# A change to a kernel

A Trainium2 kernel in raw Bass. Each change is traced through the code before it is run; then its result is given, and at the end why.

## The inputs

From the reference program:

~~~python
D_MODEL = 2048
BATCH = 1
SEQ = 256
DEPTH = 1
DEC_BATCH = 8
DEC_SEQ = 1
PAST_LEN = 2048
PAGE_SIZE = 128
A_GROUPS = 8
A_GROUP_DIM = D_MODEL // 16
A_WIDTH = A_GROUPS * A_GROUP_DIM
CHUNK = 128
B_HEADS = 8
B_HEAD_K = 128
B_HEAD_V = D_MODEL // 16
B_KW = B_HEADS * B_HEAD_K
B_VW = B_HEADS * B_HEAD_V
HGRN_CHUNK = 64
N_EXPERTS = 16
N_EXPERT_GROUPS = 4
EXPERTS_PER_GROUP = N_EXPERTS // N_EXPERT_GROUPS
TOP_K = 2
D_FF = D_MODEL // 2
ALPHA = (2.0 * DEPTH) ** 0.25
BETA = (8.0 * DEPTH) ** -0.25
LN_EPS = 1e-5
IN_COLS = 2 * A_WIDTH + 2 * B_KW + 2 * B_VW + 2 * D_MODEL
kernel_name = "hybrid_sgu_hgrn2_grouped_moe_deepnorm_step"
_drawn_inputs = setup_inputs
def setup_inputs(seed: int = 0) -> dict:
    key = jax.random.key(seed)
    ks = jax.random.split(key, 24)
    f32 = jnp.float32
    def nrm(k, shape, scale):
        return scale * jax.random.normal(k, shape, f32)
    return {
        "x_prompt": nrm(ks[0], (BATCH, SEQ, D_MODEL), 1.0),
        "x_sample": nrm(ks[1], (DEC_BATCH, DEC_SEQ, D_MODEL), 1.0),
        "state_hgrn": nrm(ks[2], (DEPTH, DEC_BATCH, B_HEADS, B_HEAD_K, B_HEAD_V), 0.5),
        "w_in": nrm(ks[3], (DEPTH, D_MODEL, IN_COLS), D_MODEL ** -0.5),
        "sgu_ln_g": 1.0 + nrm(ks[4], (DEPTH, A_WIDTH), 0.02),
        "sgu_ln_b": nrm(ks[5], (DEPTH, A_WIDTH), 0.02),
        "w_s": nrm(ks[6], (DEPTH, A_GROUPS, CHUNK, CHUNK), CHUNK ** -0.5),
        "b_s": 1.0 + nrm(ks[7], (DEPTH, A_GROUPS, CHUNK), 0.1),
        "lb_logits": nrm(ks[8], (DEPTH, B_KW), 0.5),
        "hgrn_norm_g": 1.0 + nrm(ks[9], (DEPTH, B_VW), 0.02),
        "w_out_a": nrm(ks[10], (DEPTH, A_WIDTH, D_MODEL), BETA * A_WIDTH ** -0.5),
        "w_out_b": nrm(ks[11], (DEPTH, B_VW, D_MODEL), BETA * B_VW ** -0.5),
        "w_o": nrm(ks[12], (DEPTH, D_MODEL, D_MODEL), BETA * D_MODEL ** -0.5),
        "ln1_g": 1.0 + nrm(ks[13], (DEPTH, D_MODEL), 0.02),
        "ln1_b": nrm(ks[14], (DEPTH, D_MODEL), 0.02),
        "router_w": nrm(ks[15], (D_MODEL, N_EXPERTS), D_MODEL ** -0.5),
        "router_b": nrm(ks[16], (N_EXPERTS,), 0.01),
        "w_gate": nrm(ks[17], (DEPTH, N_EXPERTS, D_MODEL, D_FF), D_MODEL ** -0.5),
        "w_up": nrm(ks[18], (DEPTH, N_EXPERTS, D_MODEL, D_FF), D_MODEL ** -0.5),
        "w_down": nrm(ks[19], (DEPTH, N_EXPERTS, D_FF, D_MODEL), BETA * D_FF ** -0.5),
        "ln2_g": 1.0 + nrm(ks[20], (DEPTH, D_MODEL), 0.02),
        "ln2_b": nrm(ks[21], (DEPTH, D_MODEL), 0.02),
    }
def setup_inputs(seed=0):
    import zlib
    import numpy as np
    out = dict(_drawn_inputs(seed))
    spreads = {}
    factors = {'sgu_ln_g': 22.142,
     'sgu_ln_b': 21.312,
     'hgrn_norm_g': 23.339,
     'ln2_g': 23.55,
     'ln2_b': 22.71,
     'router_b': 2.805,
     'b_s': 4.107}
    for name, (base, spread) in spreads.items():
        noise = np.random.default_rng([zlib.crc32(name.encode()), seed]).standard_normal(out[name].shape)
        drawn = base * np.exp(spread * noise) if base else spread * noise
        out[name] = __import__('jax').numpy.asarray(drawn.astype(out[name].dtype))
    for name, factor in factors.items():
        out[name] = (out[name] * factor).astype(out[name].dtype)
    return out
~~~

## The kernel

This version passes the check below. Parts that the changes do not touch are left out, as marked.

~~~python
from contextlib import ExitStack
import numpy as np
import concourse.bass as bass
from concourse import mybir
F32 = mybir.dt.float32
F32R = mybir.dt.float32r
I32 = mybir.dt.int32
ALU = mybir.AluOpType
ACT = mybir.ActivationFunctionType
AX = mybir.AxisListType
P = 128
D = 2048
NP_ = 256
NS = 8
T = NP_ + NS
KD = D // P
H = 8
W = H * P
FF = D // 2
E = 16
EG = 4
G4 = E // EG
CAP = 64
NOV = (2 * T) // CAP
NOVP = NOV // 2
NPAIR = E // 2
NITEM = E + NOV + 2
ALPHA = 2.0 ** 0.25
EPS = 1e-5
SLOT = 4096
FAR = 8192.0
TINY = 1e-30
GROUPS = [("f", 24, 8), ("q", 16, 8), ("i", 32, 8), ("v", 8, 8), ("g", 40, 8), ("u", 0, 8), ("ga", 48, 16), ("gb", 64, 16)]
N_IN = 80
N_OUT = 32
Q_OUT = N_OUT // 2
QUANTA = N_IN + Q_OUT + KD
QW = KD * P
UNITS = 24
W_FREE = 0
ONCE = 10
UNIT_ORDER = [(0, p, q) for p in (0, 1) for q in range(4)] + [(1, 0, 0)] + [(0, 2, q) for q in range(4)] + [(1, p, q) for p in range(3) for q in range(4) if (p, q) != (0, 0)]
LEVELS = 8
N_SC = 9
WARM_UP = 15
CUTS = (0, 2, 4, 6, 8, 10, 13, 16)
CHUNKS = len(CUTS) - 1
KEEP_WARM = 20
FIRST = 3
def start_of(name):
    n = 0
    for g, _, k in GROUPS:
        if g == name:
            return n
        n += k
    raise KeyError(name)
TILE_COL = [first + j for _, first, tiles in GROUPS for j in range(tiles)]
def tiles_done(q):
    return q + 1 if q < N_IN else N_IN + 2 * (q - N_IN + 1) if q < N_IN + Q_OUT else q + 1 + Q_OUT
def build(nc, x_t, w_in, ws_t, w00, b_s, lng, lnb, lbl, normg, state, woa, wob, wo, ln1g, ln1b, rw, rb,
          wg, wu, wd, ln2g, ln2b, y, st_p, st_s, v_s):
    with ExitStack() as ctx:
        def sem(name):
            return ctx.enter_context(nc.semaphore(name))
        HT = H * T
        where = [16512]
        def place(name, shape):
            words = int(np.prod(shape[1:]))
            t = nc.alloc_sbuf_tensor_at(name, shape, F32, offset=where[0])
            at_byte = where[0]
            where[0] += (words * 4 + 31) // 32 * 32
            return t, at_byte
        def parts(name, shape, at_byte):
            return nc.alloc_sbuf_tensor_at(name, shape, F32R, offset=at_byte)
# ... lines 75 to 81 left out
        def ring_slot(s):
            return low[:, s, :] if s < 4 else high[:, s - 4, :]
        def by_block(slot):
            return slot.rearrange("p (k n) -> p k n", k=8)
        def slot_of(m):
            return (m + 1) % 8
        def first_slot(m):
            return 2 if m == 8 else (m + 3) % 8
# ... lines 90 to 95 left out
        def hi_of(q):
            if FIRST <= q < FIRST + 2:
                return w_early[q - FIRST][:, :]
            return w_hi[q % 3 if q < N_IN + Q_OUT else q % 2]
# ... lines 100 to 103 left out
        def raw_of(q):
            return raw_early if q == FIRST + 1 else raw_w[q % 4]
        def lo_of(q):
            return lo_early[:, :] if q == FIRST + 1 else w_lo[q % 4][:, :]
        def chunk(buf, c):
            return buf.rearrange("p (k n) -> p k n", k=KD)[:, CUTS[c]:CUTS[c + 1], :]
        def chunk_of(buf, q, c):
            return buf[:, CUTS[c]:CUTS[c + 1], P * q:P * q + P]
        def raw_count(q):
            return q // 4 + (1 if q % 4 >= FIRST else 0)
# ... lines 114 to 118 left out
        def fm(region, at, tiles):
            return region[:, at:at + tiles * T].rearrange("p (k t) -> p k t", t=T)
# ... lines 121 to 144 left out
        v_dram = nc.dram_tensor("sample_v", [H, NS, P], F32, kind="Internal").ap()
# ... lines 146 to 148 left out
        def natural(tt, rows, c):
            return x1[rows, tt, 512 * c:512 * c + 512].rearrange("t (w p) -> t p w", w=4)
        def by_four(bank):
            return bank.rearrange("t (p w) -> t w p", w=4)
        def in_four(out):
            return out.rearrange("t (w p) -> t w p", w=4)
# ... lines 155 to 162 left out
        hid_out = hid.rearrange("s (b w f) -> s b w f", b=2, w=2)
        def by_two(bank):
            return bank.rearrange("s (b f w) -> s b w f", b=2, w=2)
        hidt = xtf[:, 512:1024].rearrange("p (j f s) -> p j f s", j=4, f=2)
        ob = xtf[:, 1024:1024 + D]
# ... lines 168 to 171 left out
        ident, _ = place("ident", [P, P])
        ones, _ = place("ones", [P, P])
        before = reg_qg[:, 2 * D:2 * D + P]
        quarter = before
        small, _ = place("small", [P, 648])
        at = [0]
        def take(n):
            a = at[0]
            at[0] += n
            return small[:, a:a + n]
# ... lines 182 to 208 left out
        def rtake(n):
            a = rat[0]
            rat[0] += n
            return rt[:, a:a + n]
        def t3(n=E):
            return rtake(3 * n).rearrange("p (a e) -> p a e", a=3)
# ... lines 215 to 235 left out
        def halves(buf, h, side):
            return buf[:, :, 0:NP_].rearrange("p k (b w x) -> p k b w x", w=2, x=h)[:, :, :, side, :]
        def packed(h, side):
            if h < 32:
                return halves(z, h, side)
            return z[:, :, P * side:P * side + P].rearrange("p k (b x) -> p k b x", x=h)
        def total(buf, h, side):
            return halves(buf, h, side)[:, :, :, h - 1:h].broadcast_to([P, H, NP_ // (2 * h), h])
        psum = [ctx.enter_context(nc.psum_tensor(f"bank{b}", [P, 512], F32)) for b in range(8)]
        x_in = [sem(f"x_in{q}") for q in range(CHUNKS - 1)]; side_in = sem("side_in"); par_in = sem("par_in"); ws_ready = sem("ws_ready"); ln1_in = sem("ln1_in"); router_in = sem("router_in")
        landed = [sem(f"landed{s}") for s in range(8)]
        w_used = sem("w_used"); once_in = {7: sem("once_in7"), 9: sem("once_in9")}
# ... lines 248 to 269 left out
        silu = sem("silu"); hid_ready = sem("hid_ready"); hid_tr = sem("hid_tr"); hid_ev = sem("hid_ev")
        ob_act = sem("ob_act"); ob_dve = sem("ob_dve"); weighted = sem("weighted"); pick_tr = sem("pick_tr"); pick_ev = sem("pick_ev")
        sc_mm = sem("sc_mm"); sc_ev = sem("sc_ev")
        rows_in = sem("rows_in"); gain_mm = sem("gain_mm"); gain_ev = sem("gain_ev"); xg_ready = sem("xg_ready"); shift_ready = sem("shift_ready"); shift_mm = sem("shift_mm"); shift_ev = sem("shift_ev"); rank_two = sem("rank_two"); ya_ready = sem("ya_ready"); ln2q_in = sem("ln2q_in"); quarter_ready = sem("quarter_ready"); s_part = sem("s_part"); s_avg = sem("s_avg"); lob_act = sem("lob_act"); lob_dve = sem("lob_dve"); again = sem("again"); y_ready = sem("y_ready"); ys_ready = sem("ys_ready"); y_out = sem("y_out")
        zeroed = sem("zeroed"); dve_chain = sem("dve_chain")
        I0, V0, U0, GA0, GB0 = (start_of(s) for s in ("i", "v", "u", "ga", "gb"))
        DIAG_AT, I_TR_AT, V_TR_AT = I0 + 1, (I0 + 5, V0), (V0 + 4, V0 + 8)
        LEVEL_AT = [I0 + 4, V0 + 1, V0 + 5, V0 + 10, V0 + 15, V0 + 18, V0 + 21, V0 + 24]
        KFIN_AT, STATE_AT = GA0 + 2, GA0 + 4
        SAMPLE_AT = STATE_AT + 1
        PROD_AT = SAMPLE_AT + 2
        OUT_AT = PROD_AT + 2
        assert PROD_AT + H <= GB0
        SGU_AT = OUT_AT + H - 1
        NORM_AT = SGU_AT + 4
        SUMS_AT = 8
        Y_AT = NORM_AT + 6
        block = ctx.enter_context(nc.Block())
        @block.sync
        def _(sp):
# ... lines 290 to 292 left out
            def weights(experts, m):
                a, part, q = UNIT_ORDER[m]
                rows = (FF if part == 2 else D) // 4
                return (wg, wu, wd)[part][experts[a], q * rows:(q + 1) * rows, :].rearrange("(p k) n -> p (k n)", p=P)
            def first_unit(m):
                sp.dma_start(ring_slot(first_slot(m)), weights((0, 1), m)).then_inc(landed[first_slot(m)], 16)
            def once_unit(m):
                sp.dma_start(once[m], weights((0, 1), m)).then_inc(once_in[m], 16)
# ... lines 301 to 353 left out
            for a, par in enumerate((ln2g, ln2b)):
                for nn in range(4):
                    sp.dma_start(ln2q[32 * nn:32 * nn + 32, a, :], par[512 * nn:512 * nn + 512].partition_broadcast(32)).then_inc(ln2q_in, 16)
            def store(tt, c, made):
                sp.wait_ge(ya_ready if tt else y_ready, made)
                sp.dma_start(y[P * tt:P * tt + P, 512 * c:512 * c + 512], acc[:, tt, 512 * c:512 * c + 512]).then_inc(y_out, 16)
            store(0, 0, 1)
# ... lines 361 to 372 left out
        def _(pool):
            n = [0]
            def link(ins):
                n[0] += 1
                ins.then_inc(pool_chain, 1)
                pool.wait_ge(pool_chain, n[0])
            link(pool.memset(ident[:, :], 0.0))
            link(pool.affine_select(out=ident[:, :], in_=ident[:, :], compare_op=ALU.not_equal, fill=1.0, base=0,
                                    pattern=[[-1, P]], channel_multiplier=1))
            pool.memset(eps, EPS)
            link(pool.memset(mask[:, :, :], 0.0))
            pool.affine_select(out=mask[:, 0, :], in_=mask[:, 0, :], compare_op=ALU.not_equal, fill=1.0, base=0,
                               pattern=[[-1, P]], channel_multiplier=1)
            for lv in range(5):
                h = 1 << lv
                pool.affine_select(out=mask[:, 1 + lv, :], in_=mask[:, 1 + lv, :], compare_op=ALU.is_ge, fill=1.0, base=0,
                                   pattern=[[-h, P // h], [0, h]], channel_multiplier=1)
            link(pool.memset(valid, 1.0))
            link(pool.affine_select(out=valid[:, 2:3], in_=valid[:, 2:3], compare_op=ALU.is_ge, fill=0.0, base=NS - 1,
                                    pattern=[[0, 1]], channel_multiplier=-1))
            link(pool.memset(order, 0.0))
            link(pool.affine_select(out=order, in_=order, compare_op=ALU.is_ge, fill=-TINY, base=0, pattern=[[-1, EG], [1, EG]], channel_multiplier=0))
            for out, base, step, k in ((iota_far, int(FAR), 1, CAP), (ecol, 0, 1, E), (b64, CAP, CAP, 4)):
                link(pool.iota(iota_i[:, 0:k], pattern=[[step, k]], base=base, channel_multiplier=0))
# ... lines 397 to 409 left out
            pool.wait_ge(side_in, 16 * 4)
            link(pool.affine_select(out=wsm, in_=wsm, compare_op=ALU.is_ge, fill=0.0, base=0,
                                    pattern=[[0, H], [1, P]], channel_multiplier=-1))
            pool.nop().then_inc(ws_ready, 1)
            def load_v(h):
                pool.dma_start(vb[h % 2], v_dram[h].partition_broadcast(P)).then_inc(vb_in[h % 2], 16)
# ... lines 416 to 424 left out
            def load_state(h):
                pool.dma_start(s0b[h % 4], state[:, h].rearrange("b k v -> k b v")).then_inc(s0_in[h % 4], 16)
# ... lines 427 to 459 left out
            link(pool.memset(before, 1.0))
            pool.affine_select(out=before, in_=before, compare_op=ALU.is_ge, fill=0.0, base=-1,
                               pattern=[[1, P]], channel_multiplier=-1).then_inc(consts, 1)
            pool.wait_ge(rank_mm, 1)
            link(pool.memset(quarter, 0.0))
            for off in range(-3, 4):
                link(pool.affine_select(out=quarter, in_=quarter, compare_op=ALU.not_equal, fill=0.25, base=32 * off,
                                        pattern=[[-1, P]], channel_multiplier=1))
            pool.nop().then_inc(quarter_ready, 1)
# ... lines 469 to 477 left out
        def _(pe):
# ... lines 479 to 494 left out
            def transposes(done, src, batch, evacuated):
                if batch:
                    pe.wait_ge(evacuated, 3)
                for tt in range(2):
                    for j in range(4):
                        mm = pe.transpose(psum[4 + tt][:, P * j:P * (j + 1)], src[:, 4 * batch + j, P * tt:P * tt + P], ident[:, :])
                    mm.then_inc(done, 1)
                for j in range(4):
                    mm = pe.matmul(psum[6][32 * j:32 * j + NS, 0:P], src[:, 4 * batch + j, 2 * P:2 * P + NS], ident[:, :], start=True, stop=True)
                mm.then_inc(done, 1)
# ... lines 505 to 533 left out
            def v_transposes(batch):
                pe.wait_ge(act_evac, V0 + 4 * batch + 4)
                pe.wait_ge(lvl_cp, 4 * (3 if batch == 0 else 4))
                for tt in range(2):
                    for j in range(4):
                        mm = pe.transpose(psum[4 + tt][:, P * j:P * (j + 1)], vi[:, 4 * batch + j, P * tt:P * tt + P], ident[:, :])
                    mm.then_inc(v_tr, 1)
                for j in range(4):
                    mm = pe.matmul(psum[6][32 * j:32 * j + NS, 0:P], vi[:, 4 * batch + j, 2 * P:2 * P + NS], ident[:, :], start=True, stop=True)
                mm.then_inc(v_tr, 1)
            def side(n):
# ... lines 545 to 608 left out
                if NORM_AT <= n < NORM_AT + 2:
                    for h in range(4 * (n - NORM_AT), 4 * (n - NORM_AT) + 4):
# ... lines 611 to 613 left out
                        else:
                            pe.wait_ge(sgu_ev, 9)
                            pe.wait_ge(o_sq, 1)
                        pe.matmul(b[:, 0:T], ones[:, :], osq[:, h, :], start=True, stop=True).then_inc(n_mm, 1)
            def sample_products(h):
                pe.wait_ge(s_new, h + 1)
                if h >= 2:
                    pe.wait_ge(s_qe, h - 1)
                q_of = fqk.rearrange("p a h b -> p (a h b)")[:, NS * (H + h):NS * (H + h) + 32]
                for j in range(4):
                    mm = pe.matmul(psum[5 + 2 * (h % 2)][32 * j:32 * j + 32, 0:2 * P], q_of, s0b[h % 4][:, 2 * j:2 * j + 2, :], start=True, stop=True)
                mm.then_inc(s_q, 1)
            def sample_out(h):
                pe.wait_ge(s_qe, h + 1)
                for c in range(2):
                    mm = pe.matmul(psum[6][:, NS * h:NS * h + NS], outer[:, P * c:P * c + P], own[:, c, :], start=(c == 0), stop=(c == 1))
                mm.then_inc(s_o, 1)
            def split_of(q, kk):
                pe.wait_ge(lo_ready, q + 1 - FIRST)
                return tuple(w.rearrange("p (k n) -> p k n", k=kk) for w in (hi_of(q), lo_of(q)))
            pe.wait_ge(warm, 1)
            for _ in range(WARM_UP):
                pe.matmul(psum[7][:, 0:P], ones[:, :], ones[:, :], start=True, stop=True)
            for c in range(CHUNKS):
                for n in range(FIRST):
# ... lines 639 to 653 left out
            for r in range(Q_OUT):
# ... lines 655 to 662 left out
                if r == SUMS_AT + 1:
                    pe.wait_ge(rw_ready, 1)
                    for a, w in enumerate((rwg, rwb)):
                        mm = pe.matmul(psum[7][:, KD * E * a:KD * E * (a + 1)], ones[:, :], w.rearrange("p k e -> p (k e)"), start=True, stop=True)
                    mm.then_inc(sums_mm, 1)
            def raw_logits(batch):
                if batch == 0:
                    pe.wait_ge(sums_ready, 1)
                for g in range(4):
                    k = 4 * batch + g
                    mm = pe.matmul(psum[7][32 * g:32 * g + E, 0:T], rwg[:, k, :], xt[:, k, :], start=(batch == 0), stop=(batch == 3))
                return mm
            def to_tm(batch, js=range(4), done=True):
                for tt in range(3):
                    m = P if tt < 2 else NS
                    if batch:
                        pe.wait_ge(h_ev, 3 * (batch - 1) + tt + 1)
                    for j in js:
                        if tt == 2 and batch < 3:
                            mm = pe.matmul(psum[6][32 * j:32 * j + NS, 0:P], xt[:, 4 * batch + j, 2 * P:2 * P + NS], ident[:, :], start=True, stop=True)
                        else:
                            mm = pe.transpose(psum[4 + tt][0:m, P * j:P * (j + 1)], xt[:, 4 * batch + j, P * tt:P * tt + m], ident[:, :])
                    if done:
                        mm.then_inc(h_tr, 1)
            for j in range(KD):
                n = N_IN + N_OUT + j
                hi, lo = split_of(N_IN + Q_OUT + j, KD)
                if j == KD - 1:
                    pe.wait_ge(dve_evac, N_OUT + KD - 2)
                    to_tm(3, range(0, 2))
                gemm_tile(n, [hi[:, k, :] for k in range(KD)], [lo[:, k, :] for k in range(KD)], m_hi, m_lo)
                if j % 4 == 1 and j > 4:
                    pe.wait_ge(dve_evac, N_OUT + j - 1)
                    raw_logits(j // 4 - 1)
                    to_tm(j // 4 - 1)
            pe.wait_ge(half_stats, 1)
            to_tm(3, range(2, 3), done=False)
            pe.wait_ge(dve_evac, N_OUT + KD)
            to_tm(3, range(3, 4))
            raw_logits(3).then_inc(raw_mm, 1)
            def fill(times):
                for _ in range(times):
                    pe.matmul(psum[1][:, 0:P], ones[:, :], ones[:, :], start=True, stop=True)
            fill(2)
            pe.wait_ge(raw_ev, 1)
            for tt in range(3):
                m = P if tt < 2 else NS
                mm = pe.matmul(psum[0][0:m, E * tt:E * (tt + 1)], lg_fm[:, P * tt:P * tt + m], group_sum, start=True, stop=True)
            mm.then_inc(lg_mm, 1)
            fill(KEEP_WARM)
            pe.wait_ge(sel_ready, 1)
            pe.wait_ge(consts, 2)
            pe.matmul(psum[2][:, 0:3 * E], before[:, :], sel.rearrange("p a e -> p (a e)"), start=True, stop=False)
            for s in range(2):
                mm = pe.matmul(psum[2][:, E * (s + 1):3 * E].rearrange("p (a e) -> p a e", e=E), ones[:, :],
                               sel[:, s:s + 1, :].broadcast_to([P, 2 - s, E]), start=False, stop=(s == 1))
            mm.then_inc(rank_mm, 1)
            for s in range(3):
                mm = pe.matmul(psum[3][:, 0:E], ones[:, :], sel[:, s, :], start=(s == 0), stop=(s == 2))
            mm.then_inc(count_mm, 1)
            fill(2)
            def gather_part(p, r):
                b = psum[7 - r % 2]
                pe.wait_ge(g_ev, p * 4 + (r + 1))
                for j in range(4):
                    for tt in range(3):
                        k = 4 * r + j
                        mm = pe.matmul(b[:, P * j:P * (j + 1)], x1[:, tt, P * k:P * k + P],
                                       pick[:, tt, :, :].rearrange("p a s -> p (a s)"), start=(tt == 0), stop=(tt == 2))
                mm.then_inc(g_mm, 1)
            def gather(p, parts):
                pe.wait_ge(picked, p + 1)
                pe.wait_ge(pick_ev, p)
                for r in parts:
                    gather_part(p, r)
            def unit(i, m, first=False):
                if first and m in once:
                    pe.wait_ge(once_in[m], 32)
                    return once[m]
                if first and m < ONCE:
                    pe.wait_ge(landed[first_slot(m)], 16)
                    return ring_slot(first_slot(m))
                pe.wait_ge(landed[slot_of(m)], i * 48 + 16 * ((m - 2) // 8 + 1))
                return ring_slot(slot_of(m))
            def gate_or_up(i, a, part, q, first):
                wt = unit(i, UNIT_ORDER.index((a, part, q)), first).rearrange("p (k n) -> p k n", k=4)
                for kk in range(4):
                    k = 4 * q + kk
                    for half in range(2):
                        mm = pe.matmul(psum[2 * a + part][64 * half:64 * half + 64, :], xg[:, k, CAP * a:CAP * a + CAP],
                                       wt[:, kk, 512 * half:512 * half + 512], start=(k == 0), stop=(k == KD - 1))
                mm.then_inc(w_used, 1)
            def residual(c):
                if c == 0:
                    pe.wait_ge(ln1_in, 16 * 4)
                if c == 1:
                    pe.wait_ge(ob_act, NPAIR * 2 - 1)
                    pe.wait_ge(ob_dve, NPAIR * 2 - 1)
                if c >= 2:
                    pe.wait_ge(res_ev, c - 1)
# ... lines 763 to 786 left out
                            residual(q)
            def pick_transposed(i, first=False):
                pe.wait_ge(weighted, i + 1)
                if not first:
                    pe.wait_ge(sc_ev, i * N_SC)
                for tt in range(3):
                    m = P if tt < 2 else 32
                    mm = pe.transpose(psum[7][:, P * tt:P * tt + m], pick[0:m, tt, :, :].rearrange("p a s -> p (a s)"), ident[0:m, 0:m])
                mm.then_inc(pick_tr, 1)
            def hid_transposed(i, a):
                pe.wait_ge(hid_ready, i * 2 + (a + 1))
                for j in range(4):
                    mm = pe.transpose(psum[2 * a][:, P * j:P * (j + 1)], hid[:, P * j:P * (j + 1)], ident[:, :])
                mm.then_inc(hid_tr, 1)
            def down(i, a, gathered_next=True, first=False):
                if a == 0 and not gathered_next:
                    pe.wait_ge(res_ev, 4)
                pe.wait_ge(hid_ev, i * 2 + (a + 1))
                pe.wait_ge(ob_act, i * 2 + (a + 1))
                pe.wait_ge(ob_dve, i * 2 + (a + 1))
                for q in range(4):
                    wt = unit(i, UNIT_ORDER.index((a, 2, q)), first).rearrange("p (k n) -> p k n", k=2)
                    for kk in range(2):
                        k = 2 * q + kk
                        for nn in range(4):
                            mm = pe.matmul(psum[4 + nn // 2][64 * (nn % 2):64 * (nn % 2) + 64, :], hidt[:, k % 4, k // 4, :],
                                           wt[:, kk, 512 * nn:512 * nn + 512], start=(k == 0), stop=(k == 7))
                    mm.then_inc(w_used, 1)
            def gain_out():
                for c in range(4):
                    rows = slice(32 * c, 32 * c + 2)
                    mm = pe.matmul(psum[c if c < 2 else 4 + c][:, :], ident[rows, 32 * c:32 * c + 1].broadcast_to([2, P]), ln2_rows[rows, :], start=True, stop=True)
                return mm
            def down_last(i):
                pe.wait_ge(rows_in, 16 * 8)
                pe.wait_ge(pick_ev, i + 1)
                gain_out().then_inc(gain_mm, 1)
                hid_transposed(i, 1)
                pe.wait_ge(hid_ev, i * 2 + 2)
                pe.wait_ge(ob_act, i * 2 + 2)
                pe.wait_ge(ob_dve, i * 2 + 2)
                for c in range(4):
                    if c >= 2:
                        pe.wait_ge(lob_act, c - 1)
                        pe.wait_ge(lob_dve, c - 1)
                    wt = by_block(unit(i, 20 + c))
                    for k in range(8):
                        for half in range(2):
                            mm = pe.matmul(psum[4 + c % 2][64 * half:64 * half + 64, 0:256], hidt[:, k % 4, k // 4, :],
                                           wt[:, k, 256 * half:256 * half + 256], start=(k == 0), stop=(k == 7))
                        if c and k == 3:
                            scatter_last(i, c - 1)
                    mm.then_inc(w_used, 1)
                scatter_last(i, 3)
                for nn in range(4):
                    mm = pe.matmul(psum[4][32 * nn:32 * nn + 32, :], pick_t[:, 2 * P:2 * P + 32], ob[:, 512 * nn:512 * nn + 512], start=True, stop=True)
                mm.then_inc(sc_mm, 1)
            def scatter_last(i, c):
                if c < 3:
                    pe.wait_ge(lob_act, c + 1)
                    pe.wait_ge(lob_dve, c + 1)
                else:
                    pe.wait_ge(ob_act, i * 2 + 3)
                    pe.wait_ge(ob_dve, i * 2 + 3)
                if c == 0:
                    pe.wait_ge(gain_ev, 4)
                for tt in range(2):
                    if c:
                        pe.wait_ge(sc_ev, i * N_SC + 2 * (c - 1) + tt + 1)
                    pe.matmul(psum[6 + tt][:, :], pick_t[:, P * tt:P * tt + P], ob[:, 512 * c:512 * c + 512], start=True, stop=True).then_inc(sc_mm, 1)
            def scatter(i):
                pe.wait_ge(ob_act, i * 2 + 3)
                pe.wait_ge(ob_dve, i * 2 + 3)
                pe.wait_ge(pick_ev, i + 1)
                pe.wait_ge(g_ev, i * 4 + 10)
                for nn in range(4):
# ... lines 863 to 871 left out
                if not first and not own:
                    scatter(i - 1)
                if last:
                    pe.wait_ge(res_ev, 4)
                gate_or_up(i, 1, 0, 0, first)
                hid_transposed(i, 0)
                pick_transposed(i, first)
                down(i, 0, not last, first)
                expert(i, 1)
                if last:
                    down_last(i)
                else:
                    gather(i + 1, range(3))
                    hid_transposed(i, 1)
                    gather(i + 1, range(3, 4))
                    down(i, 1)
                    if own:
                        scatter(i)
            pe.wait_ge(picked, 1)
            pair(0, first=True)
            with pe.Fori(1, NPAIR - 1) as i:
                pair(i)
            def sample_average(n):
                pe.wait_ge(s_part, n + 1)
                pe.matmul(psum[0][:, n:n + 1], quarter, mv[:, 2, n:n + 1], start=True, stop=True).then_inc(s_avg, 1)
            def norm_bank(tt, c):
                return psum[(0, 1, 2, 4)[c] if tt == 0 else (5, 6, 7, 3)[c]]
            def carried(c, ready):
                pe.wait_ge(xg_ready, ready)
                pe.matmul(norm_bank(1, c)[:, :], ident[:, :], scaled_acc[:, 1, 512 * c:512 * c + 512], start=True, stop=False)
            def shifted(tt, c):
                rows = slice(32 * c, 32 * c + 2)
                pe.matmul(norm_bank(tt, c)[:, :], shift_rows[rows, P * tt:P * tt + P], ln2_rows[rows, :], start=(tt == 0), stop=True).then_inc(rank_two, 1)
            def last_norm(made):
                carried(0, made + 2)
                pe.wait_ge(sc_ev, (NPAIR - 1) * N_SC + 8)
                carried(1, made + 4)
                pe.wait_ge(shift_ready, 1)
                for tt in range(2):
                    coef = stat[:, 0, 4, 0:2] if tt == 0 else mv[:, 1, 0:3:2]
                    for c in range(4):
                        mm = pe.matmul(psum[0][32 * c:32 * c + 2, P * tt:P * tt + P], coef, ident[:, :], start=True, stop=True)
                mm.then_inc(shift_mm, 1)
                carried(2, made + 5)
                pe.wait_ge(shift_ev, 1)
                shifted(0, 0)
                shifted(1, 1)
                shifted(1, 2)
                pe.wait_ge(sc_ev, NPAIR * N_SC)
                shifted(0, 3)
                shifted(1, 0)
                shifted(0, 1)
                shifted(0, 2)
                pe.wait_ge(quarter_ready, 1)
                pe.wait_ge(y_ready, 1)
                sample_average(0)
                carried(3, made + 7)
                sample_average(1)
                shifted(1, 3)
            pe.wait_ge(plan_ready, 1)
            pairs = pe.value_load(plan[0:1, 0:1], min_val=0, max_val=NOVP)
            pair(NPAIR - 1, last=True)
            with pe.If(pairs < 1):
                last_norm(0)
            with pe.Else():
                gather(NPAIR, range(4))
                with pe.Fori(0, pairs) as j:
                    pair(j + NPAIR, own=True)
                pe.wait_ge(sc_ev, pairs * N_SC + NPAIR * N_SC)
                gain_out().then_inc(gain_mm, 1)
                last_norm(7)
        @block.scalar
        def _(act):
            evac_of = {}
            n = 0
            for name, _, tiles in GROUPS:
                for j in range(tiles):
                    evac_of[n] = (name, j)
                    n += 1
            def hi_part(q):
                if q < QUANTA:
                    if q >= FIRST + 2:
                        ahead = 3 if q < N_IN + Q_OUT + 2 else 2
                        act.wait_ge(gemm, tiles_done(q - ahead))
                    act.wait_ge(raw_in[q % 4], 16 * raw_count(q))
                    act.copy(hi_of(q), raw_of(q)).then_inc(hi_ready, 1)
# ... lines 958 to 969 left out
            def exps(lv):
                if lv:
                    act.wait_ge(lvl_mm, 4 * (lv + 1))
                    act.wait_ge(lvl_up, lv)
                else:
                    act.wait_ge(logf, 1)
                    act.wait_ge(zeroed, 1)
                h = 1 << lv
                act.activation(packed(h, 1), halves(pcum, h, 1), ACT.Exp).then_inc(lvl_exp, 1)
                act.activation(packed(h, 0), halves(scum, h, 0), ACT.Exp).then_inc(lvl_exp, 1)
# ... lines 980 to 1059 left out
            for r, tt in ((0, 0), (0, 1), (0, 2), (1, 0), (1, 1), (1, 2), (3, 2), (2, 0), (2, 1), (2, 2), (3, 0), (3, 1)):
# ... lines 1061 to 1065 left out
                else:
                    act.activation(in_four(out), by_four(psum[4 + tt][0:m, :]), ACT.Identity, bias=bias, scale=scale).then_inc(x1_ready, 1)
            act.sem_inc(ob_act, 1)
            def pair(i, last=False):
                for a in range(2):
                    act.wait_ge(w_used, i * UNITS + (W_FREE + (8, 20)[a]))
                    if last and a:
                        act.activation(hid, psum[2][:, :], ACT.Silu).then_inc(silu, 1)
                    else:
                        act.activation(hid_out, by_two(psum[2 * a][:, :]), ACT.Silu).then_inc(silu, 1)
                    act.wait_ge(hid_tr, i * 2 + (a + 1))
                    act.copy(hidt.rearrange("p j f s -> p (j f s)"), psum[2 * a][:, :]).then_inc(hid_ev, 1)
                    if a == 0:
                        act.wait_ge(pick_tr, i + 1)
                        act.copy(pick_t, psum[7][:, 0:2 * P + 32]).then_inc(pick_ev, 1)
                    if last and a:
                        act.wait_ge(gain_mm, 1)
                        for c in range(4):
                            act.copy(ln2_gain[:, 512 * c:512 * c + 512], psum[c if c < 2 else 4 + c][:, :]).then_inc(gain_ev, 1)
                        act.activation(spare[:, 2:3], eps, ACT.Sqrt)
                        for c in range(4):
                            act.wait_ge(w_used, i * UNITS + (W_FREE + 20 + c + 1))
                            act.copy(ob[64:128, 512 * c:512 * c + 256], psum[4 + c % 2][0:64, 0:256]).then_inc(lob_act if c < 3 else ob_act, 1)
                    else:
                        act.wait_ge(w_used, i * UNITS + (W_FREE + (13, 24)[a]))
                        act.copy(ob[64 * a:64 * a + 64, 0:512], psum[4][0:64, :])
                        act.copy(ob[64 * a:64 * a + 64, 512:1024], psum[4][64:128, :]).then_inc(ob_act, 1)
            with act.Fori(0, NPAIR - 1) as i:
                pair(i)
            pair(NPAIR - 1, last=True)
            act.wait_ge(plan_ready, 1)
            pairs = act.value_load(plan[0:1, 0:1], min_val=0, max_val=NOVP)
            with act.If(pairs > 0):
                with act.Fori(0, pairs) as j:
                    pair(j + NPAIR)
                act.wait_ge(gain_mm, 2)
                for c in range(4):
                    act.copy(ln2_gain[:, 512 * c:512 * c + 512], psum[c if c < 2 else 4 + c][:, :]).then_inc(gain_ev, 1)
                act.wait_ge(again, 3)
            act.wait_ge(l_var, 3)
            act.activation(mv[:, 0:2, 2], mv[:, 0:2, 1], ACT.Sqrt, bias=eps).then_inc(l_std, 1)
            act.wait_ge(shift_mm, 1)
            act.copy(shift_rows[0:98, :], psum[0][0:98, 0:2 * P]).then_inc(shift_ev, 1)
            for made, c in ((2, 1), (3, 2), (5, 0), (8, 3)):
                act.wait_ge(rank_two, made)
                act.activation(acc[:, 1, 512 * c:512 * c + 512], psum[(5, 6, 7, 3)[c]][:, :], ACT.Identity, scale=mv[:, 1, 3:4]).then_inc(ya_ready, 1)
            act.wait_ge(l_var, 4)
            act.activation(mv[:, 2, 2:3], mv[:, 2, 1:2], ACT.Sqrt, bias=eps).then_inc(l_std, 1)
            act.wait_ge(ys_ready, 1)
            for nn in range(2, 4):
                act.dma_start(y[2 * P:2 * P + NS, 512 * nn:512 * nn + 512], acc_s[32 * nn:32 * nn + NS, :]).then_inc(y_out, 16)
        @block.vector
        def _(dve):
            chain = [0]
            def link(ins):
                chain[0] += 1
                ins.then_inc(dve_chain, 1)
                dve.wait_ge(dve_chain, chain[0])
            def lo_to(q_end):
                while lo_next[0] <= min(q_end, QUANTA - 1):
                    q = lo_next[0]
                    dve.wait_ge(hi_ready, q + 1 - FIRST)
                    dve.tensor_tensor(lo_of(q), raw_of(q), hi_of(q).bitcast(F32), ALU.subtract).then_inc(lo_ready, 1)
                    lo_next[0] += 1
            lo_next = [FIRST]
            dve.memset(ones[:, :], 1.0).then_inc(warm, 1)
            dve.memset(up[:, 0:4096], 0.0).then_inc(zeroed, 1)
            for c in range(CHUNKS):
                part = slice(CUTS[c], CUTS[c + 1])
                dve.wait_ge(xh_ready, c + 1)
                dve.tensor_tensor(x_lo[:, part, :], raw_x[:, part, :], x_hi[:, part, :].bitcast(F32), ALU.subtract).then_inc(xl_ready, 1)
                for q in range(FIRST):
                    dve.wait_ge(first_hi, FIRST * c + q + 1)
                    dve.tensor_tensor(chunk_of(lo_first, q, c), chunk_of(first_raw, q, c), chunk(hi_of(q), c).bitcast(F32), ALU.subtract).then_inc(first_lo, 1)
            lo_to(4)
            dve.wait_ge(par_in, 16 * 3)
            dve.wait_ge(consts, 1)
            dve.tensor_tensor(lbw[:, 1, :], lbw[:, 0, :], lbw[:, 0, :], ALU.subtract).then_inc(lb_sub, 1)
            dve.wait_ge(lb_exp, 1)
            link(dve.memset(own, 0.0))
            for c in range(2):
                dve.tensor_copy(own[:, c, c:NS:2], ident[:, c:P:34])
            dve.tensor_reduce(group_sum.unsqueeze(2), ident[:, :].rearrange("p (g e) -> p e g", g=4)[:, 0:E, :], AX.X, ALU.add)
            link(dve.reciprocal(lbw[:, 2, :], lbw[:, 1, :]))
            link(dve.tensor_tensor(lbw[:, 2, :], lbw[:, 1, :], lbw[:, 2, :], ALU.mult))
            link(dve.tensor_tensor(lbw[:, 3, :], lbw[:, 2, :], lbw[:, 2, :], ALU.subtract))
# ... lines 1152 to 1163 left out
            def evac_tm(tr, ev, dst, batch):
                for tt in range(2):
                    dve.wait_ge(tr, 3 * batch + tt + 1)
                    dve.tensor_copy(dst[:, tt, 512 * batch:512 * batch + 512], psum[4 + tt][:, :]).then_inc(ev, 1)
                dve.wait_ge(tr, 3 * batch + 3)
                for j in range(4):
                    at_col = 512 * batch + P * j
                    ins = dve.tensor_copy(dst[0:NS, 2, at_col:at_col + P], psum[6][32 * j:32 * j + NS, 0:P])
                ins.then_inc(ev, 1)
# ... lines 1173 to 1195 left out
            def decay(lv, n):
                h = 1 << lv
                dve.wait_ge(lvl_exp, 2 * lv + 2)
                dve.tensor_tensor(packed(h, 1), packed(h, 1), halves(qf, h, 1), ALU.mult)
                dve.tensor_tensor(packed(h, 0), packed(h, 0), halves(kf, h, 0), ALU.mult).then_inc(lvl_z, 1)
                lo_to(n + 4)
                link(dve.tensor_tensor(halves(scum, h, 0), halves(scum, h, 0), total(pcum, h, 1), ALU.add))
                dve.tensor_tensor(halves(pcum, h, 1), halves(pcum, h, 1), total(pcum, h, 0), ALU.add).then_inc(lvl_up, 1)
                dve.wait_ge(lvl_up, lv + 1)
            def level_done(lv, n):
                lo_to(n + 2)
                copies(lv)
                if lv < 7:
                    lo_to(n + 3)
                    decay(lv + 1, n)
# ... lines 1211 to 1309 left out
            def merged_lo(r):
                dve.wait_ge(mh_ready, r + 1)
                two = slice(2 * r, 2 * r + 2)
                dve.tensor_tensor(m_lo[:, two, :], gb[:, two, :], m_hi[:, two, :].bitcast(F32), ALU.subtract).then_inc(ml_ready, 1)
# ... lines 1314 to 1344 left out
            def h_tm(batch):
                for tt in range(2):
                    dve.wait_ge(h_tr, 3 * batch + tt + 1)
                    dve.bn_stats(stat[:, tt, batch, :], psum[4 + tt][:, :])
                    dve.tensor_copy(in_four(x1[:, tt, 512 * batch:512 * batch + 512]), by_four(psum[4 + tt][:, :])).then_inc(h_ev, 1)
                dve.wait_ge(h_tr, 3 * batch + 3)
                rows = x1[0:NS, 2, 512 * batch:512 * batch + 512]
                for j in range(4):
                    ins = dve.tensor_copy(in_four(rows)[:, :, 32 * j:32 * j + 32], by_four(psum[6][32 * j:32 * j + NS, 0:P]))
                ins.then_inc(h_ev, 1)
                dve.wait_ge(h_ev, 3 * batch + 3)
                dve.bn_stats(stat[0:NS, 2, batch, :], rows)
            def last_stats(half):
                for tt in range(3):
                    m = P if tt < 2 else NS
                    dve.wait_ge(h_tr, 9 + 3 * half + tt + 1)
                    ins = dve.bn_stats(stat[0:m, tt, 3 + half, :], psum[4 + tt][0:m, 256 * half:256 * half + 256])
                return ins
# ... lines 1363 to 1400 left out
            def by_group(a):
                return a.rearrange("p a (g e) -> p (a g) e", e=EG)
            def places(out, values, n, beats):
                link(dve.tensor_tensor(beats, values.unsqueeze(2).broadcast_to([P, n, EG, EG]),
                                       values.unsqueeze(3).broadcast_to([P, n, EG, EG]), ALU.subtract))
                flat = beats.rearrange("p g e f -> p g (e f)")
                link(dve.tensor_tensor(flat, flat, order.rearrange("p e f -> p (e f)").unsqueeze(1).broadcast_to([P, n, EG * EG]), ALU.is_gt))
                link(dve.tensor_reduce(out, beats.rearrange("p g e f -> p (g e) f"), AX.X, ALU.add))
# ... lines 1409 to 1424 left out
            def choose(p):
                dve.tensor_tensor(pick[:, :, :, :], iota_far.unsqueeze(1).unsqueeze(1).broadcast_to([P, 3, 2, CAP]),
                                  sel_at[:, :, bass.ds(p * 2, 2)].unsqueeze(3).broadcast_to([P, 3, 2, CAP]), ALU.is_equal).then_inc(picked, 1)
            def take_gathered(p):
                for r in range(4):
                    dve.wait_ge(g_mm, p * 4 + (r + 1))
                    for k in range(4 * r, 4 * r + 4):
                        ins = dve.tensor_scalar(xg[:, k, :], psum[7 - r % 2][:, P * (k % 4):P * (k % 4) + P], gain_fm[:, 0, k:k + 1], gain_fm[:, 1, k:k + 1],
                                                ALU.mult, ALU.add)
                    ins.then_inc(g_ev, 1)
            dve.sem_inc(ob_dve, 1)
            dve.sem_inc(g_ev, 2)
            choose(0)
# ... lines 1438 to 1461 left out
            def plan_end():
                link(dve.tensor_reduce(planf[:, 0:1], nmore, AX.X, ALU.add))
                link(dve.tensor_scalar(evens, ecol[:, 0:NOVP], 2.0, None, ALU.mult))
                link(dve.tensor_tensor(evens, planf[:, 0:1].broadcast_to([P, NOVP]), evens, ALU.is_gt))
                link(dve.tensor_reduce(planf[:, 0:1], evens, AX.X, ALU.add))
                dve.tensor_copy(plan, planf).then_inc(plan_ready, 1)
            def weigh(p):
                dve.tensor_tensor(pick[:, :, :, :], pick[:, :, :, :], wt_at[:, :, bass.ds(p * 2, 2)].unsqueeze(3).broadcast_to([P, 3, 2, CAP]),
                                  ALU.mult).then_inc(weighted, 1)
            def out_part(i, c):
                dve.wait_ge(w_used, i * UNITS + (W_FREE + 20 + c + 1))
                dve.tensor_copy(ob[64:128, 512 * c + 256:512 * c + 512], psum[4 + c % 2][64:128, 0:256]).then_inc(lob_dve if c < 3 else ob_dve, 1)
            def add_part(i, c):
                for tt in range(2):
                    part = acc[:, tt, 512 * c:512 * c + 512]
                    dve.wait_ge(sc_mm, i * N_SC + (2 * c + tt + 1))
                    dve.tensor_tensor(part, part, psum[6 + tt][:, :], ALU.add).then_inc(sc_ev, 1)
            def stats_part(i, tt, c):
                dve.wait_ge(sc_ev, i * N_SC + (2 * c + tt + 1))
                return dve.bn_stats(stat[:, tt, c, :], acc[:, tt, 512 * c:512 * c + 512])
            def gain_part(tt, c):
                cols = slice(512 * c, 512 * c + 512)
                dve.tensor_tensor(scaled_acc[:, tt, cols], acc[:, tt, cols], ln2_gain[:, cols], ALU.mult).then_inc(xg_ready, 1)
            def hidden(i, a, last=False):
                dve.wait_ge(silu, i * 2 + (a + 1))
                if last:
                    dve.tensor_tensor(hid, hid, psum[3][:, :], ALU.mult).then_inc(hid_ready, 1)
                    return
                dve.tensor_tensor(hid_out, hid_out, by_two(psum[2 * a + 1][:, :]), ALU.mult).then_inc(hid_ready, 1)
            def result(i, a):
                dve.wait_ge(w_used, i * UNITS + (W_FREE + (13, 24)[a]))
                dve.tensor_copy(ob[64 * a:64 * a + 64, 1024:1536], psum[5][0:64, :])
                dve.tensor_copy(ob[64 * a:64 * a + 64, 1536:2048], psum[5][64:128, :]).then_inc(ob_dve, 1)
            def add_scattered(i):
                dve.wait_ge(sc_mm, i * N_SC + 1)
                dve.tensor_tensor(acc_s, acc_s, psum[6][:, :], ALU.add).then_inc(sc_ev, 1)
                for b in range(1, N_SC):
                    tt, nn = divmod(b - 1, 4)
                    part = acc[:, tt, 512 * nn:512 * nn + 512]
                    dve.wait_ge(sc_mm, i * N_SC + (b + 1))
                    dve.tensor_tensor(part, part, psum[6 + b % 2][:, :], ALU.add).then_inc(sc_ev, 1)
            def choose_next(i):
                dve.wait_ge(pick_tr, i + 1)
                choose(i + 1)
# ... lines 1506 to 1585 left out
            def sample_add():
                dve.wait_ge(sc_mm, NPAIR * N_SC)
                dve.tensor_tensor(acc_s, acc_s, psum[4][:, :], ALU.add).then_inc(sc_ev, 1)
            def scaled(c, made):
                cols = slice(512 * c, 512 * c + 512)
                dve.wait_ge(rank_two, made)
                dve.scalar_tensor_tensor(out=acc[:, 0, cols], in0=scaled_acc[:, 0, cols], scalar=mv[:, 0, 3:4], in1=psum[(0, 1, 2, 4)[c]][:, :],
                                         op0=ALU.mult, op1=ALU.add).then_inc(y_ready, 1)
            def last_norm(own):
# ... lines 1595 to 1605 left out
                dve.wait_ge(xg_ready, 8 if own else 15)
                scaled(0, 1)
                scaled(1, 6)
                dve.wait_ge(s_part, 1)
                dve.wait_ge(s_avg, 1)
                link(dve.tensor_tensor(ms[:, 2:3], ms[:, 0:1], psum[0][:, 0:1], ALU.subtract))
                link(dve.tensor_tensor(ms[:, 2:3], ms[:, 2:3], ms[:, 2:3], ALU.mult))
                dve.tensor_tensor(ms[:, 1:2], ms[:, 1:2], ms[:, 2:3], ALU.add).then_inc(s_part, 1)
                scaled(2, 7)
                scaled(3, 4)
                dve.wait_ge(s_avg, 2)
                dve.tensor_copy(ms[:, 0:1], psum[0][:, 0:1])
# ... lines 1618 to 1647 left out
def kernel(**inputs):
# ... lines 1649 to 1670 left out
    for name, v in f32.items():
        arrays[name] = np.ascontiguousarray(v)
        args.append(nc.dram_tensor(name, arrays[name].shape, F32, kind="ExternalInput").ap())
    for name, shape in (("y", (T, D)), ("st_p", (H, P, P)), ("st_s", (NS, H, P, P)), ("v_rows", (NS, W))):
        args.append(nc.dram_tensor(name, shape, F32, kind="ExternalOutput").ap())
# ... lines 1676 to 1680 left out
~~~

## The check

Each version is built for the chip and then run in the instruction-level simulator with its race detector on. The run must end, and the outputs must be finite and agree with the reference within bounds. A version can fail by a data race, a semaphore race, a deadlock, NaN or inf, wrong values, a read of memory that it has not written, or a refusal by the build. The simulator fills memory that was never written with NaN and refuses most reads of bytes that still belong to an earlier tile.

## Change 1, to the kernel above

~~~diff
--- before.py
+++ after.py
@@ -700,9 +700,9 @@
             pe.wait_ge(dve_evac, N_OUT + KD)
             to_tm(3, range(3, 4))
             raw_logits(3).then_inc(raw_mm, 1)
-            def fill(times):
+            def fill(times, bank=psum[1]):
                 for _ in range(times):
-                    pe.matmul(psum[1][:, 0:P], ones[:, :], ones[:, :], start=True, stop=True)
+                    pe.matmul(bank[:, 0:P], ones[:, :], ones[:, :], start=True, stop=True)
             fill(2)
             pe.wait_ge(raw_ev, 1)
             for tt in range(3):
@@ -821,7 +821,11 @@
                 pe.wait_ge(rows_in, 16 * 8)
                 pe.wait_ge(pick_ev, i + 1)
                 gain_out().then_inc(gain_mm, 1)
+                pe.wait_ge(ob_act, i * 2 + 2)
+                pe.wait_ge(ob_dve, i * 2 + 2)
+                fill(1, psum[5])
                 hid_transposed(i, 1)
+                fill(2, psum[5])
                 pe.wait_ge(hid_ev, i * 2 + 2)
                 pe.wait_ge(ob_act, i * 2 + 2)
                 pe.wait_ge(ob_dve, i * 2 + 2)
@@ -906,13 +910,15 @@
                 carried(0, made + 2)
                 pe.wait_ge(sc_ev, (NPAIR - 1) * N_SC + 8)
                 carried(1, made + 4)
+                carried(2, made + 5)
+                fill(5)
                 pe.wait_ge(shift_ready, 1)
                 for tt in range(2):
                     coef = stat[:, 0, 4, 0:2] if tt == 0 else mv[:, 1, 0:3:2]
                     for c in range(4):
                         mm = pe.matmul(psum[0][32 * c:32 * c + 2, P * tt:P * tt + P], coef, ident[:, :], start=True, stop=True)
                 mm.then_inc(shift_mm, 1)
-                carried(2, made + 5)
+                fill(2)
                 pe.wait_ge(shift_ev, 1)
                 shifted(0, 0)
                 shifted(1, 1)
@@ -1106,11 +1112,15 @@
             act.activation(mv[:, 0:2, 2], mv[:, 0:2, 1], ACT.Sqrt, bias=eps).then_inc(l_std, 1)
             act.wait_ge(shift_mm, 1)
             act.copy(shift_rows[0:98, :], psum[0][0:98, 0:2 * P]).then_inc(shift_ev, 1)
-            for made, c in ((2, 1), (3, 2), (5, 0), (8, 3)):
+            def scaled(c, made):
                 act.wait_ge(rank_two, made)
                 act.activation(acc[:, 1, 512 * c:512 * c + 512], psum[(5, 6, 7, 3)[c]][:, :], ACT.Identity, scale=mv[:, 1, 3:4]).then_inc(ya_ready, 1)
+            scaled(1, 2)
+            scaled(2, 3)
+            scaled(0, 5)
             act.wait_ge(l_var, 4)
             act.activation(mv[:, 2, 2:3], mv[:, 2, 1:2], ACT.Sqrt, bias=eps).then_inc(l_std, 1)
+            scaled(3, 8)
             act.wait_ge(ys_ready, 1)
             for nn in range(2, 4):
                 act.dma_start(y[2 * P:2 * P + NS, 512 * nn:512 * nn + 512], acc_s[32 * nn:32 * nn + NS, :]).then_inc(y_out, 16)
~~~

### Trace

1. The hunks, in order.
   - `fill` gains a `bank` argument, default `psum[1]`.
   - `down_last` waits for `ob_act` and `ob_dve` at `i * 2 + 2` earlier, does one fill into `psum[5]`, then `hid_transposed(i, 1)`, then two more fills into `psum[5]`.
   - PE `last_norm`: `carried(2, made + 5)` (bank 7) moves ahead of `shift_ready`. `fill(5)` and `fill(2)` write bank 1.
   - ACT: the loop over `(made, c)` becomes `scaled`. The call for c=3 moves behind the `l_var` 4 wait and the Sqrt on `mv[:, 2, 2:3]`.

2. Is the new form of `fill` legal? It writes `bank[:, 0:P]`, 128 fp32 columns in one bank, with `ones` for both operands. The warm-up uses the same matmul shape. `ones` is written by the DVE memset before `warm`, and PE waits for `warm`. The default `psum[1]` exists when the def runs. The function is defined in the same PE body as its new callers.

3. Is bank 5 free at the first fill of `down_last`? The call is with i = 7.
   - The earlier contents come from `down(7, 0)`, banks 4 and 5. DVE `result(7, 0)` reads bank 5 in two copies, and the second one increments `ob_dve`.
   - `dve.sem_inc(ob_dve, 1)` gives 1 and each `result` adds 1, so `result(7, 0)` brings it to 16. The new wait is `7 * 2 + 2 = 16`.
   - ACT's `ob_act` follows the same count, but it reads bank 4 only.
   
   The reads of bank 5 are therefore complete before the fill. `gain_out` writes banks 0, 1, 6 and 7, so it does not meet bank 5.

4. Can the earlier waits block for ever?
   - ACT reaches its ob copies for a=0 on `w_used` 7*24+13. Units 0..12 are 8 + 1 + 4 = 13, all issued by PE before `expert(i, 1)`.
   - ACT's a=0 half also needs `hid_tr` 15 and `pick_tr` 8, both issued before `down(7, 0)`.
   - DVE's `result(7, 0)` needs only `w_used` 13. If DVE runs `hidden(7, 1)` first, that needs `silu` 16, which needs `w_used` 20, and PE has passed this too.
   
   Neither producer needs `hid_tr` 16, the increment now held behind the waits. The body of the DVE's last pair is left out, so its exact order is not visible.

5. What follows the fills in bank 5? The c=1 group of `down_last` writes `psum[4 + c % 2]` with `start=(k == 0)` on both 64-partition halves. The Trainium skill's PSUM page says that such a first matmul clears the bits over the bank and quadrants it writes and overwrites. The filled 128.0 values vanish from columns 0:256. The only readers afterwards, the `lob` copies for c=1, take `0:256` after `w_used` 22. Matmuls complete in program order by the TensorE page, so the fills land earlier. `hid_transposed(i, 1)` writes bank 2, and ACT's `hidt` copy reads bank 2, apart from bank 5.

6. `carried(2)` writes bank 7 earlier. Who may still read bank 7?
   - In the `pairs < 1` path the last use is `scatter_last(i, 3)`, tt=1, read by `add_part(i, 3)`. `pe.wait_ge(sc_ev, (NPAIR - 1) * N_SC + 8)` waits for 71, and the eighth increment of pair 7 is exactly that add. This wait stands before `carried(1)`, hence before the moved call.
   - ACT's `ln2_gain` copy of bank 7 is closed by `pe.wait_ge(gain_ev, 4)` in `scatter_last`.
   - Its operand `scaled_acc[:, 1, 1024:1536]` is still guarded by `xg_ready` at `made + 5`, unchanged by the move.

7. In the Else path, `gain_out` writes banks 0, 1, 6, 7 again, and ACT copies them with `gain_ev` 5..8. PE has no printed `gain_ev` wait here, so what protects bank 7 and bank 1 from the moved and new writes? The chain is `xg_ready` 12, incremented by `gain_part`, which reads `ln2_gain`. The DVE wait in front of it is in left-out lines. The unchanged `carried(1, made + 4)` overwrites bank 6, read by ACT's third gain copy, on the same chain. Bank 1's copy comes before that one on ACT's in-order queue, so a chain covering bank 6 covers bank 1. Bank 7, the fourth copy, needs the DVE to have waited for all four. That line is not printed and is not guessed at. Whether this path runs also depends on the routing.

8. Can `carried(2)` before `shift_ready` deadlock? It needs five gain parts from DVE. The first printed DVE wait for a product of the shift matmuls is `scaled(0, 1)`, on `rank_two` 1. It stands behind `dve.wait_ge(xg_ready, 8 if own else 15)`, so every gain part has been issued by then. A cycle would need a DVE wait for a product of the shift matmuls ahead of the fifth gain part, in left-out lines, and no printed line has one.

9. The bank 1 fills in `last_norm`: `hidden(7, 0)` read bank 1 before `hid_ready` 15, which PE waited for. The gain copy is covered by `gain_ev` 4 in the main path. Next, `shifted(0, 1)` uses `start=(tt == 0)`, True, and replaces the fill values. DVE reads bank 1 only at `rank_two` 6. During `fill(2)` ACT copies bank 0, a different bank. The open accumulations in banks 5, 6 and 7 are not touched, so their `start=False` additions still find their bits set.

10. ACT's last part: the order of columns is 1, 2, 0, 3 with `rank_two` 2, 3, 5, 8, the same as before, so each `ya_ready` count still names the same columns for `store`.
    - Could `l_var` 4 depend on `scaled(3, 8)`? DVE's sample path runs `scaled(2, 7)`, `scaled(3, 4)`, then `s_avg` 2.
    - PE issues `sample_average(1)` before `shifted(1, 3)` and never waits for `ya_ready`; only SP's `store` does.
    
    So `l_var` 4 can arrive with `ya_ready` at 3. Its exact increment is in left-out lines. Bank 3 receives no later PE write, so the delayed read returns `shifted(1, 3)`'s result. The local name `scaled` in the ACT body does not touch DVE's function.

11. Weighing: every changed access in the printed code is ordered. The riskiest one in the printed main path is the first fill into bank 5, closed by `pe.wait_ge(ob_dve, i * 2 + 2)`. The moved `carried(2)` is closed by the `sc_ev` 71 wait there. The residue is the Else path's bank 7 against ACT's fourth gain copy, whose DVE guard is unseen. The forecast is a pass.

Verdict before the run: it passes the check (chance of passing: 85 in 100).

### Result

The version passed the check.

## Why change 1 passed

A near version failed with a data race:

~~~text
PsumBankConflict: PSUM bank conflict (core 0): PE WRITE(bank5) and the earlier DVE READ(bank5) both use PSUM bank 5, partitions 0-31, and nothing orders them: the earlier instruction is DVE instruction #976 and engine PE is only synchronized with DVE instructions through #975.
Prior Instruction I-11124 : DVE TensorCopy wait:S[w_used]>=181 out=[dt.float32@xt_52_set+2048:[[4224, 64], [1, 512]]] in=[dt.float32@bank5_set:[[512, 64], [1, 512]]] 
[cut]
~~~

From that version to this one:

~~~diff
--- before.py
+++ after.py
@@ -822,4 +822,6 @@
                 pe.wait_ge(pick_ev, i + 1)
                 gain_out().then_inc(gain_mm, 1)
+                pe.wait_ge(ob_act, i * 2 + 2)
+                pe.wait_ge(ob_dve, i * 2 + 2)
                 fill(1, psum[5])
                 hid_transposed(i, 1)
~~~

The easiest place to break was `fill(1, psum[5])` in `down_last`. It writes a bank that DVE may still be reading in `result(7, 0)`: `dve.tensor_copy(ob[64 * a:64 * a + 64, 1024:1536], psum[5][0:64, :])`, then the copy from `psum[5][64:128, :]`, which increments `ob_dve`.

The line that keeps it right is `pe.wait_ge(ob_dve, i * 2 + 2)` before the fill. With i = 7 it waits for 16: one from `dve.sem_inc(ob_dve, 1)` and fifteen from `result(0, 0)` to `result(7, 0)`.

The near version lacked the two waits there. Its message names a PE write and an earlier DVE read of bank 5, with `S[w_used]>=181`. That is 7 * 24 + 13, so the reader is the first copy of `result(7, 0)`, DVE #976, while PE was ordered with DVE only through #975. The writer is not printed; it is likely that first fill. By the printed code `ob_act` guards a bank 4 read, so `ob_dve` is the wait that matters.

Before the change, the same two waits stood in front of the c loop, the first write of bank 5 in `down_last`. The rule comes from the message and from the Trainium skill's PSUM page: two engines on the same bank and quadrant must be ordered.

On a chip. No chip run of this version is shown, and a pass in the simulator leaves that open.

The trace in hindsight. The forecast was right. Step 3 decided it: `ob_dve` reaches 16 only after the second bank 5 copy of `result(7, 0)`.

Step 5 has false words: "The only readers afterwards, the `lob` copies for c=1". The c=3 copies also read bank 5, since 4 + 3 % 2 = 5, and ACT later reads it in `scaled(0, 5)`. Each follows a fresh `start=True` group, so the conclusion stands.

Steps 4, 7, 8 and 10 leaned partly on left-out DVE lines. The pass settles steps 4, 8 and 10 for the simulated run. The Else path's bank 7 order in step 7 is settled only if that run took the path, which is not shown.

To carry over. When a warm-up matmul is inserted into a PSUM bank ahead of that bank's existing waits, check that the last reader's completion semaphore is waited for before the new write, with the count worked out for that pair.
